# A change to a kernel

A Trainium2 kernel in raw Bass. Each change is traced through the code before it is run; then its result is given, and at the end why.

## The inputs

From the reference program:

~~~python
D_MODEL = 1024
BATCH = 1
SEQ = 1024
DEPTH = 1
D_PLE = 256
D_MIX = D_MODEL
ATTN_HEADS = 8
HEAD_DIM = 64
D_ATTN = ATTN_HEADS * HEAD_DIM
POOL_WINDOWS = (2, 4, 8, 16)
POOL_GROUPS = len(POOL_WINDOWS)
D_POOL = D_MIX - D_ATTN
POOL_CH = D_POOL // POOL_GROUPS
D_IN = 3 * D_ATTN + ATTN_HEADS + D_POOL
D_FF = int(math.ceil(8 * D_MODEL / 3 / 256) * 256)
Q_BLOCK = 128
RMS_EPS = 1e-6
DEPTH_2 = 2
CHUNK = 64
MEM_LEN = 256
MEM_HEADS = 4
MEM_W = MEM_HEADS * HEAD_DIM
MIX_W = D_MODEL
BR_W = MIX_W - MEM_W
A_HEADS = BR_W // HEAD_DIM
B_HEADS = BR_W // (2 * HEAD_DIM)
LORA_W = 64
LORA_A = 64
N_A = DEPTH_2 // 2
N_B = DEPTH_2 - N_A
A_SHIFT = 3 * BR_W + LORA_W + LORA_A
A_IN = A_SHIFT + BR_W + 2 * MEM_W
B_IN = 2 * BR_W + 2 * MEM_W
NORM_EPS = 1e-6
LNX_EPS = 64e-5
_drawn_inputs = setup_inputs
def setup_inputs(seed=0):
    out = dict(first_inputs(seed))
    for name, value in second_inputs(seed + 1).items():
        if name != "x":
            out[name + "_2"] = value
    return out
def setup_inputs(seed=0):
    import zlib
    import numpy as np
    out = dict(_drawn_inputs(seed))
    spreads = {}
    factors = {'mem_norm_2': 8.0,
     'a_w2_2': 8.398,
     'a_lnx_b_2': 13.529,
     'b_lam_k1_2': 4.654,
     'b_subln_2': 15.966,
     'a_a0_2': 6.11,
     'a_k_k_2': 6.032,
     'a_k_a_2': 4.831,
     'a_lnx_w_2': 4.992,
     'kv_norm_2': 3.589}
    for name, (base, spread) in spreads.items():
        noise = np.random.default_rng([zlib.crc32(name.encode()), seed]).standard_normal(out[name].shape)
        drawn = base * np.exp(spread * noise) if base else spread * noise
        out[name] = __import__('jax').numpy.asarray(drawn.astype(out[name].dtype))
    for name, factor in factors.items():
        out[name] = (out[name] * factor).astype(out[name].dtype)
    return out
~~~

## The kernel

This version passes the check below. Parts that the changes do not touch are left out, as marked.

~~~python
import itertools
import math
from contextlib import ExitStack
import numpy as np
import concourse.bass as bass
import concourse.mybir as mybir
F32 = mybir.dt.float32
F32R = mybir.dt.float32r
F16 = mybir.dt.float16
I32 = mybir.dt.int32
ALU = mybir.AluOpType
ACT = mybir.ActivationFunctionType
# ... lines 13 to 15 left out
S = 1024
KT = D // P
ST = S // P
HALF = 512
# ... lines 20 to 24 left out
ATT_W = ATT_H * HD
# ... lines 26 to 28 left out
FT = FF // P
PLE = 256
MEM = 256
MEM_W = 256
BR = 768
BT = BR // P
LORA = 64
LNX_EPS = 64e-5
CH = 64
# ... lines 38 to 48 left out
    def __init__(self, sem, table, first):
        self.sem, self.table, self.first, self.n = sem, table, first, 0
    def up(self, event, by=1):
        self.n += by
        assert not self.first or event not in self.table, event
        self.table[event] = self.n
        return self.sem, by
    def at(self, event):
        if self.first:
            return self.sem, self.table.get(event, 1)
        return self.sem, self.table[event]
# ... lines 60 to 71 left out
    def __init__(self, shared, name):
        self.shared, self.name = shared, name
    def up(self, event, by=1):
        return self.shared.up((self.name, event), by)
    def at(self, event):
        return self.shared.at((self.name, event))
class Signals:
    def __init__(self, nc, ctx, known):
        self.nc, self.ctx, self.known, self.by_name = nc, ctx, known, {}
        self.first = "built" not in known
# ... lines 82 to 94 left out
class Kernel:
    X, XH, XL, RING = 0, 8192, 16384, 24576
    SLOTS, SLOT = 4, 2048
    CONST = RING + SLOTS * SLOT
    F = CONST + 2432
    COLS = 53200
    R = F + 15360
    def __init__(self, nc, ctx, A, out, known):
# ... lines 103 to 105 left out
        self.pieces = {}
# ... lines 107 to 110 left out
        self.scratch = {n: nc.dram_tensor(n, shape, F32).ap() for n, shape in (
# ... lines 112 to 120 left out
        self.vec, at = {}, 0
# ... lines 122 to 129 left out
        self.up, self.upi, self.eye = self.const(CH), self.const(CH), self.const(CH)
# ... lines 131 to 184 left out
    def __init__(self, k):
        self.k, self.s, self.id = k, k.s, k.new_id()
# ... lines 187 to 190 left out
    def pe(self, pe):
        pass
# ... lines 193 to 200 left out
    def __init__(self, k, one=False):
        super().__init__(k)
        self.one = one
class Ring(Step):
    def __init__(self, k, slots):
        super().__init__(k)
        self.slots = tuple(slots)
# ... lines 208 to 240 left out
    def __init__(self, k, **events):
        super().__init__(k)
        self.events = events
    def wait(self, engine, name):
        for signal, event in self.events.get(name, ()):
# ... lines 246 to 248 left out
    def pe(self, pe):
        self.wait(pe, "pe")
# ... lines 251 to 257 left out
    def __init__(self, k, col, n):
        self.bufs, self.n = [k.at(col + j * HALF, HALF) for j in range(n)], 0
        self.had = [None] * n
# ... lines 261 to 266 left out
    def __init__(self, k):
        super().__init__(k)
        self.rows, self.gain = k.at(k.R, 2, P), k.at(k.F + 16384, D)
# ... lines 270 to 288 left out
    def __init__(self, k, begin):
        super().__init__(k)
        self.rows = begin.rows
# ... lines 292 to 307 left out
        at = k.R
# ... lines 309 to 362 left out
class VectorRows(Step):
    def __init__(self, k, begin):
        super().__init__(k)
        self.rows = begin.rows
    def sp(self, sp):
        k, s = self.k, self.s
        sp.wait_ge(*s.made.at("rows"))
        at = 0
        for name, n in VEC_ROWS:
# ... lines 372 to 374 left out
            done = 0
            while done < n:
                m = min(n - done, P - at % P)
                sp.dma_start(self.rows[at % P:at % P + m, at // P, :], v[done:done + m, :]).then_inc(*s.dma_vec.up((name, done), 16))
                at, done = at + m, done + m
class MoreRows(Step):
    def __init__(self, k, rows):
        super().__init__(k)
        self.rows = rows
# ... lines 384 to 389 left out
    def __init__(self, hi, lo, ready, by=HALF):
        self.hi, self.lo, self.ready, self.by, self.waited = hi, lo, ready, by, set()
# ... lines 392 to 398 left out
    def __init__(self, k, i, row, dma, junk, hi, lo, col, n_cols=D):
        super().__init__(k)
        self.i, self.row, self.dma, self.junk, self.hi, self.lo = i, row, dma, junk, hi, lo
        self.n = n_cols // P
        self.ss, self.r = col[:, 0:1], col[:, 1:2]
        self.bank, self.scaled = 4 + 2 * (i % 2), ("row_scaled", self.id)
# ... lines 405 to 412 left out
        act.activation(self.r, self.r, ACT.Exp, scale=-0.5).then_inc(*s.row_r.up(self.id))
# ... lines 414 to 418 left out
    def __init__(self, k, i, row, dma, junk, hi, lo, col, gain, before):
        super().__init__(k, i, row, dma, junk, hi, lo, col)
        self.gain, self.before, self.mean = gain, before, col[:, 2:3]
# ... lines 422 to 439 left out
    def __init__(self, k, row):
        super().__init__(k)
        self.row = row
# ... lines 443 to 445 left out
        name, event = row.scaled
# ... lines 447 to 453 left out
    def __init__(self, k, row):
        super().__init__(k)
        self.row = row
# ... lines 457 to 467 left out
    def __init__(self, k, stat, y, gain, gain_event, hn, row_hi, row_lo, x_events, y_free=None):
        self.k, self.s, self.id, self.stat, self.gain, self.gain_event, self.hn = k, k.s, k.new_id(), k.tok[:, stat], gain, gain_event, hn
        self.y, self.x_events = y, x_events
        self.y_free = y_free or (lambda j: [("row_added", (self.id, j - 4))] if j > 3 else [])
        self.rows = [NormedRow(k, self, j, row_hi, row_lo) for j in range(ST)] if hn else None
# ... lines 473 to 477 left out
    def __init__(self, k, of, j):
        super().__init__(k)
        self.of, self.j, self.stat = of, j, of.stat[:, j]
# ... lines 481 to 489 left out
    def __init__(self, k, of, j, events):
        super().__init__(k)
        self.of, self.j, self.events = of, j, events
    def dve(self, dve):
        k, s, of, j = self.k, self.s, self.of, self.j
        for name, event in self.events:
            dve.wait_ge(*s[name].at(event))
        for name, event in of.x_events(j):
# ... lines 498 to 502 left out
    def __init__(self, k, of, j, events):
        super().__init__(k)
        self.of, self.j, self.events, self.row = of, j, events, of.rows[j]
    def act(self, act):
        k, s, of, j = self.k, self.s, self.of, self.j
        for name, event in self.events:
# ... lines 509 to 521 left out
    def __init__(self, k, of, j, row_hi, row_lo):
        tok = slice(j * P, (j + 1) * P)
        self.id, self.n, self.bank = k.new_id(), KT, 4 + 2 * (j % 2)
        self.row, self.scaled = of.hn(j), ("row_normed", (of.id, j))
        self.hi, self.lo = row_hi[:, :, tok], row_lo[:, :, tok]
class FfnRow(Step):
    def __init__(self, k, of, j, p, junk):
        super().__init__(k)
        self.of, self.j, self.p, self.junk, self.stat = of, j, p, junk, of.stat[:, j]
# ... lines 531 to 538 left out
        name, event = of.gain_event
# ... lines 540 to 545 left out
def out_products(k, pieces, op, of):
    order = [(c, j) for first in (0, 4) for c in range(2) for j in range(first, first + 4)]
# ... lines 548 to 563 left out
def row_gain(k, n, at, row, events=()):
    return Dma(k, k.at(at, D), row.partition_broadcast(P), f"dma_gain{n % 2}", events)
class XRows:
    def __init__(self, k, of):
        self.id, self.hn = of.id, lambda j: k.x[:, j, :]
class Rsqrt(Step):
    def __init__(self, k, acc, out, bank, width, summed):
        super().__init__(k)
        self.acc, self.out, self.bank, self.width, self.summed = acc, out, bank, width, summed
        self.n = acc.shape[1]
    def pe(self, pe):
        k, s = self.k, self.s
        pe.wait_ge(*s.sq_added.at(self.summed))
        k.bank_free(pe, self.bank)
        pe.matmul(k.ps[:, self.bank, 0:self.n], k.ones, self.acc, start=True, stop=True).then_inc(*s.sq_total.up(self.id))
        k.free[self.bank] = ("step_act", (self.id, "ln"))
# ... lines 580 to 585 left out
        act.activation(self.out, self.out, ACT.Exp, scale=-0.5).then_inc(*s.rstd.up(self.id))
class SumSquares(Step):
    def __init__(self, k, tiles, acc, waits=()):
        super().__init__(k)
        self.tiles, self.acc, self.waits = tiles, acc, waits
        self.turns, self.squares = {}, k.sq_x
        self.summed = self.id, len(tiles) - 1
# ... lines 593 to 595 left out
    def act(self, act):
        s = self.s
        for name, event in self.waits:
            act.wait_ge(*s[name].at(event))
        for j, tile in enumerate(self.tiles):
            buf, was = self.turns[j] if j else (self.acc, None)
# ... lines 602 to 612 left out
    def __init__(self, k, src, nk, n, gain=None, only=None, hold=0):
        self.k, self.s, self.src, self.nk, self.n, self.gain = k, k.s, src, nk, n, gain
        self.only, self.hold = only, hold
# ... lines 616 to 619 left out
        k, at = self.k, slot
        self.slot, self.before = slot, before
# ... lines 622 to 630 left out
    def __init__(self, k, w):
        super().__init__(k)
        self.w = w
# ... lines 634 to 639 left out
    def __init__(self, k, w):
        super().__init__(k)
        self.w = w
# ... lines 643 to 648 left out
    def __init__(self, k, w):
        super().__init__(k)
        self.w = w
# ... lines 652 to 663 left out
    def __init__(self, k, w, x, evict, i, h=0, n=HALF, col=0):
# ... lines 665 to 667 left out
        self.span = slice(h * HALF, h * HALF + n)
        self.bank = k.next_bank()
        self.out = k.ps[:, self.bank, 0:n]
        w.last = self.id
# ... lines 672 to 703 left out
    def __init__(self, k, pieces, x, j, evict, n, c=0):
# ... lines 705 to 743 left out
    def __init__(self, k, of, units, act_later=False):
        super().__init__(k)
        self.of, self.at, self.weights, self.act_later = of, units, of.weights, act_later
        self.first, self.last = units[0] == 0, units[-1] == of.units() - 1
        self.paces = any(q in units for q in (0, of.units() // 2))
# ... lines 749 to 751 left out
    def pe(self, pe):
        self.of.pe(pe, self.at)
# ... lines 754 to 760 left out
    def __init__(self, k, dst, scale=1.0):
        self.k, self.s, self.dst, self.scale = k, k.s, dst, scale
# ... lines 763 to 779 left out
    def __init__(self, k, of):
        super().__init__(k, None)
        self.of = of
# ... lines 783 to 787 left out
        for name, event in of.y_free(j):
# ... lines 789 to 792 left out
        name, event = of.gain_event
# ... lines 794 to 796 left out
class EvictSigmoid(Evict):
    def __init__(self, k, e, bufs, bufs_free):
        super().__init__(k, None)
        self.e, self.bufs, self.bufs_free = e, bufs, bufs_free
        self.seq = []
# ... lines 802 to 805 left out
    def buf(self, st):
        return self.bufs[self.seq.index(st.id) % len(self.bufs)]
# ... lines 808 to 844 left out
    def __init__(self, k, dst, bias):
        super().__init__(k, dst)
        self.bias = bias
# ... lines 848 to 862 left out
    def __init__(self, k, dst, zt, dz, mu):
        super().__init__(k, dst)
        self.zt, self.dz, self.mu = zt, dz, mu
        self.seq = []
# ... lines 867 to 893 left out
class EvictStore(Evict):
    def __init__(self, k, bufs, row, count):
        super().__init__(k, None)
        self.bufs, self.row = bufs, row
        self.seq = count
# ... lines 899 to 902 left out
    def buf(self, st):
        return self.bufs[self.seq.index(st.id) % 2]
# ... lines 905 to 917 left out
class EvictGate(EvictStore):
    def __init__(self, k, bufs, gated, row, count):
        super().__init__(k, bufs, row, count)
        self.gated = gated
# ... lines 922 to 942 left out
    def sp(self, sp, st):
        s, n = self.s, self.seq.index(st.id)
        sp.wait_ge(*s.stage_gated.at(st.id))
        sp.dma_start(self.k.scratch["gates"][:, self.row + st.i, st.span], self.buf(st)).then_inc(*s[f"dma_stage{n % 2}"].up(st.id, 16))
class Gated(Step):
    def __init__(self, k, of):
        super().__init__(k)
        self.of = of
# ... lines 951 to 958 left out
class Forget(Step):
    def __init__(self, k, z, a, one, copied):
        super().__init__(k)
        self.z, self.a, self.one, self.copied = z, a, one, copied
# ... lines 963 to 968 left out
        act.activation(self.a, self.a, ACT.Exp, scale=-1.0).then_inc(*s.step_act.up("exp"))
# ... lines 970 to 980 left out
    def sp(self, sp):
        s = self.s
        sp.wait_ge(*s.step_dve.at("neg_c"))
        sp.dma_start(self.k.scratch["negc"], self.z).then_inc(*s.dma_misc.up("neg_c", 16))
        sp.wait_ge(*s.dma_misc.at("neg_c"))
class Pooling(Step):
    def __init__(self, k, u, sums, inv, pw, mix, copied):
        super().__init__(k)
        self.u, self.sums, self.inv, self.pw, self.mix, self.copied = u, sums, inv, pw, mix, copied
# ... lines 990 to 1001 left out
        for name, event in self.copied:
# ... lines 1003 to 1009 left out
    def group_dve(self, dve, g):
# ... lines 1011 to 1015 left out
        while step < win:
            to = bufs[0]
# ... lines 1018 to 1022 left out
        first, rest = slice(LEAD, LEAD + win), slice(LEAD + win, LEAD + S)
# ... lines 1024 to 1035 left out
    def __init__(self, k, of, g):
        super().__init__(k)
        self.of, self.g = of, g
# ... lines 1039 to 1042 left out
    def __init__(self, k, of, g):
        super().__init__(k)
        self.of, self.g, self.bank = of, g, 4 + 2 * (g % 2)
# ... lines 1046 to 1061 left out
class MixSplit(Step):
    def __init__(self, k, key, j, q, h, src, op, factor, waits):
        super().__init__(k)
        self.q, self.key, self.j, self.h, self.src, self.op, self.factor, self.waits = q, key or self.id, j, h, src, op, factor, waits
        self.span = slice(h * HALF, (h + 1) * HALF)
    def lo_on_pool(self, q):
        return q % 2 == 1
    def dve(self, dve):
        s, j, q, span = self.s, self.j, self.q, self.span
        if j is not None:
            for name, event in self.waits(j):
                dve.wait_ge(*s[name].at(event))
            if self.factor(j) is not None:
                dve.tensor_tensor(self.src[j][:, span], self.src[j][:, span], self.factor(j), ALU.mult).then_inc(*s.mixed.up((self.key, j)))
# ... lines 1076 to 1079 left out
    def act(self, act):
        s, j, span = self.s, self.j, self.span
        if j is not None:
# ... lines 1083 to 1087 left out
            act.copy(self.op.hi[j][:, span], self.src[j][:, span]).then_inc(*s.hi_of_x.up((self.key, j)))
    def pool(self, pool):
        s, q, span = self.s, self.q, self.span
# ... lines 1091 to 1102 left out
class EvictHidden(Evict):
    def __init__(self, k, at):
        super().__init__(k, None)
        self.g = k.at(at, 2, S)
        self.hi, self.lo = ([k.rounded(at + (b + q) * S, S) for q in range(2)] for b in (2, 4))
        self.down_done = {}
    def freed(self, st):
        return ("multiplied" if st.i % 2 else "silu_g"), (st.i // 2, st.h)
    def act(self, act, st):
# ... lines 1112 to 1119 left out
        else:
# ... lines 1121 to 1123 left out
            act.copy(self.hi[n % 2][:, st.span], g).then_inc(*s.g_hi.up((n, h)))
# ... lines 1125 to 1135 left out
    def __init__(self, k, ws, hidden, y, p, j, c, bank=None):
# ... lines 1137 to 1165 left out
    def __init__(self, k, rows, events):
        super().__init__(k)
        self.rows, self.events = rows, events
    def sp(self, sp):
        s = self.s
        for name, event in self.events:
            sp.wait_ge(*s[name].at(event))
        sp.dma_start(self.rows, self.k.A["p"].rearrange("l b s d -> (l b s) d").rearrange("(i p) d -> p i d", p=P)).then_inc(*s.dma_p.up("p", 16))
class PleTurn(Step):
    def __init__(self, k, rows, f, h, op, done):
        super().__init__(k)
        self.rows, self.f, self.h, self.op, self.done, self.bank = rows, f, h, op, done, 6 + f
        self.span = span_of(h)
# ... lines 1179 to 1186 left out
    def act(self, act):
        k, s = self.k, self.s
        act.wait_ge(*s.turn.at(self.id))
        act.wait_ge(*s.linear.at(self.done))
        act.copy(self.op.hi[self.f][:, self.span], k.ps[:, self.bank, :]).then_inc(*s.hi_of_x.up(self.id))
# ... lines 1192 to 1197 left out
    def __init__(self, k, out, src, name, events=()):
        super().__init__(k)
        self.out, self.src, self.name, self.events = out, src, name, events
# ... lines 1201 to 1204 left out
        for name, event in self.events:
            sp.wait_ge(*s[name].at(event))
        sp.dma_start(self.out, self.src).then_inc(*s[self.name].up(self.id, 16))
class Attention:
    def __init__(self, k, n, q, keys, v, out, sc, pt, on, nkeys, bias, diff=False, out_banks=2, ready=lambda i, iq: (), pairs=None):
# ... lines 1210 to 1223 left out
    def buf(self, iq, h):
        return (2 * iq + h) % 4
    def steps(self, fill, beside):
        part = lambda kind, t, *more: [kind(self.k, self, *divmod(t, ST), *more)]
        last = self.n * ST - 1
# ... lines 1229 to 1259 left out
    def steps_across(self, fill=lambda t, place: []):
        last = self.n * ST - 1
# ... lines 1262 to 1280 left out
        for first in range(0, nj, 4):
# ... lines 1282 to 1299 left out
    def __init__(self, k, of, i, iq):
        super().__init__(k)
        self.of, self.i, self.iq = of, i, iq
class Alone(Step):
    def __init__(self, k, step, engine):
        super().__init__(k)
        self.step, self.engine = step, engine
# ... lines 1307 to 1309 left out
    def pe(self, pe):
        if self.engine == "pe":
            self.step.pe(pe)
# ... lines 1313 to 1330 left out
        for name, event in of.ready(i, iq):
# ... lines 1332 to 1348 left out
    def __init__(self, k, of, i, iq, heads=(0, 1)):
        super().__init__(k, of, i, iq)
        self.heads = heads
# ... lines 1352 to 1368 left out
    def __init__(self, k, of, i, iq, heads=(0, 1)):
        super().__init__(k, of, i, iq)
        self.heads = heads
# ... lines 1372 to 1395 left out
class Values(AttentionStep):
    def __init__(self, k, of, i, iq, n):
        super().__init__(k, of, i, iq)
        g, w = of.groups(i, iq), of.heads
        self.turned, self.valued = g[n * w:n * w + w], g[n * w - w:n * w] if n else []
    def pe(self, pe):
        k, s, of, i, iq = self.k, self.s, self.of, self.i, self.iq
        for g, h, first, m in self.turned:
# ... lines 1404 to 1412 left out
    def values_across(self, pe):
        k, s, of, i, iq = self.k, self.s, self.of, self.i, self.iq
        _, _, first, m = self.valued[0]
# ... lines 1416 to 1418 left out
        for g, _, _, _ in self.valued:
# ... lines 1420 to 1429 left out
        for g, h, first, m in self.turned:
# ... lines 1431 to 1437 left out
        for g, h, first, m in self.turned:
# ... lines 1439 to 1444 left out
    def __init__(self, k, of, i, iq, n):
        super().__init__(k, of, i, iq)
        self.g, _, self.first, self.m = of.groups(i, iq)[n]
        self.bank = 4 + self.g % 2
# ... lines 1449 to 1458 left out
        k, s, of, first, m = self.k, self.s, self.of, self.first, self.m
# ... lines 1460 to 1466 left out
    def __init__(self, k, sub, means, sq, spread, gates, gate_events):
        self.k, self.sub, self.means, self.gate_events = k, sub, means, gate_events
        self.sq, self.spread, self.gates = ([k.at(at, 2 * P) for at in ats] for ats in (sq, spread, gates))
# ... lines 1470 to 1474 left out
        self.n, self.span = (i * ST + iq) // 2, slice((iq - 1) * P, (iq + 1) * P)
# ... lines 1476 to 1482 left out
        for g, _, _, _ in of.groups(i, iq - 1) + of.groups(i, iq)[:1]:
# ... lines 1484 to 1522 left out
        at = 4 * (2 * (iq - 1) % 16) + 2
# ... lines 1524 to 1526 left out
class PairMean(PairStep):
# ... lines 1528 to 1536 left out
    def sp(self, sp):
        k, s, of, n = self.k, self.s, self.of, self.n
        rows = k.scratch["pairs"][n]
        name, event = of.pairs.gate_events[n // 2]
# ... lines 1541 to 1543 left out
        sp.dma_start(self.gate, k.scratch["gates"][:, self.i, self.span]).then_inc(*s.dma_gate.up(n, 16))
# ... lines 1545 to 1587 left out
class ForgetBiasRows:
    def __init__(self, k, at, bufs):
        self.k, self.s = k, k.s
        self.cb, self.bb = k.at(at, 2, S), [k.at(b, S) for b in bufs]
        self.masked, self.made = None, set()
    def load(self, sp, i):
        sp.dma_start(self.cb, self.k.scratch["negc"][2 * i:2 * i + 2, :].partition_broadcast(P)).then_inc(*self.s.dma_cb.up(("cb", i), 16))
# ... lines 1595 to 1617 left out
    def __init__(self, k, bias, att):
        super().__init__(k)
        self.bias, self.att = bias, att
# ... lines 1621 to 1625 left out
    def __init__(self, k, strip):
        self.k, self.s, self.strip = k, k.s, strip
# ... lines 1628 to 1637 left out
class MemoryAttention:
# ... lines 1639 to 1653 left out
    def done(self):
        return [("turned_out", self.key(self.N - 1))], [("out_copied", self.key(self.N - 1))]
class MemoryScores(Step):
    def __init__(self, k, of, t):
        super().__init__(k)
        self.of, self.t = of, t
        self.i, self.iq = divmod(t, ST)
# ... lines 1661 to 1692 left out
    def __init__(self, k, of, t):
        super().__init__(k)
        self.of, self.t = of, t
# ... lines 1696 to 1721 left out
    def __init__(self, k, of, t):
        super().__init__(k)
        self.of, self.t = of, t
        self.i = t // ST
# ... lines 1726 to 1748 left out
    def __init__(self, k, of, t):
        super().__init__(k)
        self.of, self.t = of, t
        self.i, self.iq = divmod(t, ST)
    def pe(self, pe):
        k, s, of, t, b = self.k, self.s, self.of, self.t, 6 + self.t % 2
        pe.wait_ge(*s.scaled_out.at(of.key(t)))
        pe.transpose(k.ps[:, b, P:2 * P], of.on[:, t % 2, :], k.ident).then_inc(*s.turned_out.up(of.key(t)))
# ... lines 1757 to 1760 left out
class KeyNorms:
    def __init__(self, k, key, n2, sqs):
        self.k, self.key, self.n2, self.sqs = k, key, k.at(n2, S)[0:12], [k.at(at, S) for at in sqs]
# ... lines 1764 to 1767 left out
    def stored(self):
        return [(f"dma_kk{p % 2}", p) for p in (BT - 2, BT - 1)]
class KeyStep(Step):
    def __init__(self, k, of, p):
        super().__init__(k)
        self.of, self.p, self.sq = of, p, of.sqs[p % 2]
# ... lines 1774 to 1797 left out
        act.activation(n2, n2, ACT.Exp, scale=-0.5).then_inc(*s.step_act.up("n2_exp"))
# ... lines 1799 to 1803 left out
class KeySpread(KeyStep):
# ... lines 1805 to 1817 left out
            dve.wait_ge(*s[f"dma_kk{p % 2}"].at(p - 2))
        dve.scalar_tensor_tensor(self.sq, self.of.key[:, p, :], k.vec["a_k_k_2"][:, p:p + 1], k.banks(4 + 2 * (p % 2)),
                                 ALU.mult, ALU.mult).then_inc(*s.kk_normed.up(p))
    def sp(self, sp):
        s, p = self.s, self.p
        sp.wait_ge(*s.kk_normed.at(p))
# ... lines 1824 to 1864 stand in the diff
    def room(self, *shape, dtype=F32):
        shape = shape or (BT, CH)
        n = math.prod(shape)
        cols = n if dtype == F32 else n // 2
        room = next(r for r in self.rooms if r[0] + cols <= r[1])
        ap = self.k.at(room[0], cols)
# ... lines 1871 to 1882 left out
    def order(self, engine):
        out = []
        for m in range(-3, NCH):
            chunk = {"S": m, "A": m + 1, "P": m + 2, "B": m + 2, "E": m + 3, "L": m + 3}
            for c in self.ORDER[engine].split():
                if 0 <= chunk[c] < NCH and (c != "L" or chunk[c] % 2 == 0):
                    out.append(("I" if c in "AB" else c, chunk[c]))
        return out
    def first(self, engine):
        order = self.order(engine)
# ... lines 1893 to 1898 stand in the diff
            next(parts[part, m])
        if not begin:
            for (part, m), g in parts.items():
                assert next(g, None) is None, (part, m)
    def sp(self, sp):
        pass
    def pe(self, pe, begin=False):
        self.run_parts("PE", dict(L=lambda m: self.low_rank_pe(pe, m), E=lambda m: self.elementwise_pe(pe, m), P=lambda m: self.products_pe(pe, m),
                            I=lambda m: self.inverse_pe(pe, m), S=lambda m: self.state_pe(pe, m)), begin)
    def act(self, act, begin=False):
        self.run_parts("ACT", dict(L=lambda m: self.low_rank_act(act, m), E=lambda m: self.elementwise_act(act, m), P=lambda m: self.products_act(act, m),
# ... lines 1910 to 1919 stand in the diff
    def pool(self, pool, begin=False):
        self.run_parts("POOL", dict(L=lambda m: self.nothing(2), E=lambda m: self.elementwise_pool(pool, m), P=lambda m: self.products_pool(pool, m),
                            I=lambda m: self.nothing(13), S=lambda m: self.nothing(4)), begin)
    def nothing(self, n):
        for _ in range(n):
            yield
# ... lines 1926 to 1934 left out
        name, event = self.k.free[b]
# ... lines 1936 to 1953 left out
        k, s, first = self.k, self.s, self.low_rank_bank(m)
# ... lines 1955 to 1961 left out
    def low_rank_act(self, act, m):
        s = self.s
        for half in range(2):
            pairs = slice(3 * half, 3 * half + 3)
            for dst, to in (("tw", self.tw), ("ta", self.ta)):
                act.wait_ge(*s["biased_" + dst].at((m, half)))
                self.k.act_set = None
                act.activation(to[:, pairs], to[:, pairs], ACT.Tanh, scale=0.5).then_inc(*s.tanh.up((dst, m, half)))
# ... lines 1970 to 1973 left out
    def elementwise_pool(self, pool, m):
# ... lines 1975 to 1986 left out
        pool.wait_ge(*s.e_pinv.at(m))
        pool.tensor_tensor(self.kb, self.kp, self.pinv, ALU.mult).then_inc(*s.e_kb.up(m))
        yield
        yield
    def elementwise_act(self, act, m):
        s = self.s
# ... lines 1993 to 1998 stand in the diff
        act.activation(self.pinv, self.run, ACT.Exp, scale=-1.0).then_inc(*s.e_pinv.up(m))
        yield
        yield
        yield
        yield
    def elementwise_dve(self, dve, m):
# ... lines 2005 to 2011 stand in the diff
            dve.wait_ge(*s.e_kb.at(m - 1))
            dve.wait_ge(*s.e_pinv.at(m - 1))
        dve.tensor_scalar(self.ld, self.tw[:, :, of_pair], -0.5 * DECAY_C, -0.5 * DECAY_C, ALU.mult, ALU.add).then_inc(*s.step_dve.up(("ld", m)))
        dve.wait_ge(*s.step_dve.at(("ld", m)))
        dve.tensor_tensor_scan(self.run.rearrange(flat), self.reset.rearrange(flat), self.ld.rearrange(flat), 0.0,
                               ALU.mult, ALU.add).then_inc(*s.e_run.up(m))
        yield
        dve.wait_ge(*s.tanh.at(("ta", m - m % 2, 1)))
        dve.scalar_tensor_tensor(self.kp, rate, -1.0, self.half_k_a, ALU.add, ALU.mult).then_inc(*s.step_dve.up(("kp", m)))
# ... lines 2021 to 2024 left out
        dve.scalar_tensor_tensor(self.nb, rate, 1.0, kk, ALU.add, ALU.mult).then_inc(*s.e_nb.up(m))
# ... lines 2026 to 2031 left out
        dve.tensor_tensor(self.ar_e[:, :, 1, :], rC, self.pc[:, :, 1:CH + 1], ALU.mult).then_inc(*s.e_ar.up(m))
        dve.wait_ge(*s.e_pinv.at(m))
        dve.wait_ge(*s.e_nb.at(m))
        dve.scalar_tensor_tensor(self.bb, self.nb, -0.5, self.pinv, ALU.mult, ALU.mult).then_inc(*s.e_bb.up(m))
# ... lines 2036 to 2089 left out
        self.split_levels(dve, m, 1, 6)
        yield
        yield
        yield
    def split_levels(self, dve, m, first, end):
# ... lines 2095 to 2100 stand in the diff
        i = m % 2
        pool.wait_ge(*s.e_ar.at(m))
        pool.wait_ge(*s.e_pc.at(m))
        if m > 1:
            pool.wait_ge(*s.s_y.at(m - 2))
            pool.wait_ge(*s.state.at(m - 2))
        pool.tensor_copy(self.ar[i], self.ar_e)
        pool.tensor_copy(self.pt[i], self.pc[:, :, CH:CH + 1]).then_inc(*s.ar_copied.up(m))
# ... lines 2109 to 2112 left out
    def products_act(self, act, m):
# ... lines 2114 to 2118 left out
        act.copy(self.l16, self.lr[i][:, :, 0:CH]).then_inc(*s.inv_l.up(m))
# ... lines 2120 to 2126 left out
    def inverse_pe(self, pe, m):
        k, s, i = self.k, self.s, m % 2
        b, bt = 4 + 2 * i, 5 + 2 * i
        x16, xt16, w16, eyes = self.x16[i], self.xt16[i], self.w16[i], over_pairs(k.eye16)
# ... lines 2131 to 2136 left out
        for lev in range(1, 6):
# ... lines 2138 to 2147 left out
            self.heads(pe, b, BT, CH, [(xt16, w16)]).then_inc(*s.i_x.up((m, lev)))
            self.heads(pe, bt, BT, CH, [(w16, xt16)], keep=lev == 5).then_inc(*s.i_xt.up((m, lev)))
# ... lines 2150 to 2158 left out
        self.heads(pe, bt, BT, CH, [(self.r16[i], xt16)], onto=True).then_inc(*s.i_fix.up(m))
        k.free[bt] = ("inv", m)
        yield
    def inverse_dve(self, dve, m):
# ... lines 2163 to 2171 left out
        for lev in range(1, 6):
            dve.wait_ge(*s.i_w.at((m, lev)))
            dve.tensor_tensor(self.w16[i], self.bank(b), eyes, ALU.add).then_inc(*s.inv_w.up((m, lev)))
# ... lines 2175 to 2177 left out
        dve.tensor_tensor(self.r16[i], self.bank(b), self.z[i], ALU.subtract).then_inc(*s.inv_rest.up(m))
# ... lines 2179 to 2224 left out
    def state_act(self, act, m):
# ... lines 2226 to 2234 left out
        act.copy(self.rkv[0][:, :, m * CH:(m + 1) * CH], self.bank(3)).then_inc(*s.y.up(m))
# ... lines 2236 to 2247 left out
class HeadNorm:
    def __init__(self, k, y, bonus, centre):
        self.k, self.y, self.bonus, self.cmat = k, y, bonus, centre
        self.banks = [[2, 3, 4, 5, 6, 7], [2, 3, 4, 5, 2, 3]]
        self.var = [[0, 1], [6, 7]]
    def begin(self, h, pairs):
# ... lines 2254 to 2256 left out
    def done(self, h, p):
        return "step_dve", ("headed", h, p)
class NormStep(Step):
    def __init__(self, of, h, pairs):
        super().__init__(of.k)
        self.of, self.h, self.pairs = of, h, pairs
        self.span = slice(h * HALF, (h + 1) * HALF)
    def sq(self, p):
        return self.k.at(self.k.XH + p * S + self.h * HALF, HALF)
class HeadCentre(NormStep):
    def pe(self, pe):
        k, s, of, h = self.k, self.s, self.of, self.h
        for p in self.pairs:
            b = of.banks[h][p]
            k.bank_free(pe, b)
            pe.matmul(k.ps[:, b, :], of.cmat, of.y[:, p, self.span], start=True, stop=True).then_inc(*s.head_mean.up((h, p)))
# ... lines 2273 to 2279 left out
class HeadScale(NormStep):
# ... lines 2281 to 2297 left out
    def dve(self, dve):
# ... lines 2299 to 2304 left out
        for p in self.pairs:
            y = of.y[:, p, self.span]
            dve.wait_ge(*s.step_dve.at(("head", h, p)))
            dve.scalar_tensor_tensor(y, y, k.vec["a_lnx_b_2"][:, p:p + 1], of.bonus[:, p, self.span],
                                     ALU.add, ALU.add).then_inc(*s.step_dve.up(("headed", h, p)))
class FirstLowRank(Step):
    def __init__(self, k, rwkv):
# ... lines 2312 to 2317 stand in the diff
    def dve(self, dve):
        self.rwkv.dve(dve, begin=True)
    def pool(self, pool):
        self.rwkv.pool(pool, begin=True)
class RwkvSetup(Step):
    def __init__(self, k, rwkv):
        super().__init__(k)
        self.wa2 = rwkv.wa2
    def sp(self, sp):
# ... lines 2327 to 2334 stand in the diff
        self.reset, self.centre = reset, centre
    def dve(self, dve):
        k, s = self.k, self.s
        dve.tensor_tensor(self.centre, k.ident, k.block64, ALU.subtract)
        dve.memset(self.reset, 1.0).then_inc(*s.step_dve.up("reset"))
        dve.wait_ge(*s.step_dve.at("reset"))
        dve.memset(self.reset[:, :, 0:1], 0.0)
class LambdaRows(Step):
    def __init__(self, k, at):
        super().__init__(k)
        self.lam = [k.at(at + 64 * j, HD) for j in range(4)]
# ... lines 2346 to 2350 left out
    def __init__(self, k, rows, at, dist):
        super().__init__(k)
        self.lam = rows.lam
        self.e = [k.at(at + 256 + j, 1) for j in range(3)]
        self.dist = dist
# ... lines 2356 to 2381 left out
class LoraTanh(Step):
    def __init__(self, k, lora, last):
        super().__init__(k)
        self.lora, self.last = lora, last
    def act(self, act):
        act.wait_ge(*self.s.shifted.at(self.last))
        self.k.act_set = None
        act.activation(self.lora, self.lora, ACT.Tanh).then_inc(*self.s.step_act.up("lora"))
# ... lines 2390 to 2405 left out
        for at, steps in extra:
# ... lines 2407 to 2418 left out
def mixer(k):
    A, F, X, V = k.A, k.F, k.X, k.vec
    w_in, w_out = flat(A["w_in"]), flat(A["w_out"])
    x_rows = A["x"].rearrange("b s d -> (b s) d")
    q, key, v = k.at(F, 4, S), k.at(F + 4096, 4, S), k.at(F + 8192, ST, ATT_W)
# ... lines 2424 to 2426 left out
    begin = Begin(k)
# ... lines 2428 to 2442 left out
    pieces = token_pieces(k, w_in, 2 * ATT_W, ATT_W, None, room)
# ... lines 2444 to 2477 left out
    yield After(k, pool=x_read)
# ... lines 2479 to 2490 left out
    for layer in range(2):
        g, w, to = V["mem_norm_2"][:, layer * KT:(layer + 1) * KT], A["w_mem_kv_2"][layer], kv[layer]
        ev = Evict(k, lambda i, to=to: to[:, i * MEM:(i + 1) * MEM])
        kv_prods += [Product(k, columns(k, w, i * P, gain=g), mop, ev, i, 0, MEM) for i in range(2)]
        pieces = token_pieces(k, w, MEM_W, MEM_W, g)
# ... lines 2496 to 2501 left out
    pieces = [token_pieces(k, w_out, c * HALF, HALF, gains, only, hold) for c, only, hold in ((0, base, 0), (1, (*ext, F + 12288), 2))]
# ... lines 2503 to 2513 left out
    stored = [st.event() for st in k.kv_stored]
# ... lines 2515 to 2518 left out
def feed_forward(k):
    A, F, V = k.A, k.F, k.vec
# ... lines 2521 to 2524 left out
    x, late, last = k.xs, k.late, FT // 2 - 1
    down = []
    done = [("linear", k.out_done)]
    gain_rows = [row_gain(k, 1, F + 14336, A["g_ffn_post"].rearrange("l d -> (l d)"), done), row_gain(k, 0, F + 16384, A["g_ple"].rearrange("l d -> (l d)"))]
    for p in range(FT // 2):
        ids = [4 * p + j for j in range(4)]
        ws = {i: columns(k, w[i % 2], i // 2 * P, gain=V["g_ffn_pre"]) for i in ids}
        order = front(ids) if p == 0 else [(i, h) for i in ids for h in range(2)]
# ... lines 2533 to 2548 left out
    pieces = [Weights(k, w_ple[:, :, c * HALF:(c + 1) * HALF], 2, HALF) for c in range(2)]
# ... lines 2550 to 2556 left out
    after = {}
# ... lines 2558 to 2568 left out
    yield After(k, sp=[("linear", emb[-1].id)])
    yield Ring(k, base + ext + (F + 10240, F + 12288))
    gate = EvictSigmoid(k, e, k.halves(F + 16384), (e.id, ST - 1, 1))
    pieces = [token_pieces(k, flat(A["w_ple_gate"]), c * HALF, HALF, hold=2 - 2 * c) for c in range(2)]
# ... lines 2573 to 2585 left out
def layer_a(k):
    A, F, X, V = k.A, k.F, k.X, k.vec
    w_in = flat(A["a_w_in_2"])
    r, key, v, lora = k.at(X, BT, S), k.at(F, BT, S), k.at(F + 8192, BT, S), k.at(F + 16384, S)
# ... lines 2590 to 2602 left out
    order = front(range(len(jobs)))
    ws = [columns(k, w_in, col, gain=gain) for col, _, _ in jobs]
    main = [Product(k, ws[t], x, jobs[t][1], jobs[t][2], h) for t, h in order]
    k.product_banks = 4
    of = {(jobs[t][1], jobs[t][2], h): main[n].id for n, (t, h) in enumerate(order)}
    kept = [st.event() for st in k.keep]
    fetch = Dma(k, mem_kv, k.scratch["memkv"][0].rearrange("p (a b) -> p a b", a=4), "dma_x0", kept + [k.kv_stored[0].event()])
    memory = MemoryAttention(k, lambda i: q_mem[:, i, :], lambda i, h: ("copied_dve", of[ev_m, i, h]), mem_kv, fetch.event(),
# ... lines 2611 to 2623 stand in the diff
    slots_read = [("linear", main[last - 1].id)]
    yield from weave(main, *late, (8, [After(k, dve=kept), fetch]), *slots_at(11, memory.slots()),
# ... lines 2626 to 2633 stand in the diff
def gates_fetch(k, h, events):
    return Dma(k, k.at(k.XL, KT, S)[:, :, span_of(h)], k.scratch["gates"][:, :, span_of(h)], f"dma_x{2 + h}", events)
def finish_layer_a(k, stored, norm, fetch):
    A, F, X, V = k.A, k.F, k.X, k.vec
    mix, gates, tiles = k.at(X, KT, S), k.at(k.XL, KT, S), (6, 7, *range(BT))
    fetch = [fetch, gates_fetch(k, 1, stored)]
# ... lines 2640 to 2644 left out
    pieces = [token_pieces(k, A["w_out_2"][0], c * HALF, HALF, None, only, hold) for c, only, hold in ((0, base, 0), (1, (*ext, F + 8192), 0))]
# ... lines 2646 to 2664 left out
    yield from [fetch[1], gain_row, norm.begin(0, range(BT)), Prepare(k, one=True), *one[:2], Prepare(k, one=True)]
# ... lines 2666 to 2671 left out
def layer_b(k):
    A, F, X, V = k.A, k.F, k.X, k.vec
    w_in, w_kv = flat(A["b_w_in_2"]), A["w_kv_2"]
    q, key, v = k.at(X, BT, S), k.at(F, BT, S), k.at(F + 8192, ST, BR)
# ... lines 2676 to 2682 left out
    order = front(range(len(jobs)))
# ... lines 2684 to 2686 left out
    for col, n in ((0, HALF), (HALF, BR - HALF)):
        pieces = token_pieces(k, w_kv, BR + col, n, kvn)
# ... lines 2689 to 2705 left out
    yield from weave(main, (0, [After(k, sp=free, act=free, dve=free + memory.done()[0], pool=free), rows]), (4, [lam]))
# ... lines 2707 to 2714 left out
    stored = {(ev is gates[1], i, st.h): (f"dma_stage{st.h}", st.id) for (_, ev, i), two in zip(jobs, zip(prods[::2], prods[1::2])) for st in two}
# ... lines 2716 to 2723 left out
def finish_layer_b(k, att, fill, stored, x_read):
    A, F, X = k.A, k.F, k.X
    mix, last = k.at(X, KT, S), (att.n - 1, ST - 1)
# ... lines 2727 to 2729 left out
    unused = [[("scored", (att.id, 4, ST - 1, h)) for h in range(2)], [("valued", (att.id, *last))]]
# ... lines 2731 to 2737 left out
    early, mid = (*k.ring[:2], F, F + 2048), (*k.ring[2:], F + 4096, F + 12288)
    pieces = [token_pieces(k, A["w_out_2"][1], c * HALF, HALF, None, only) for c, only in ((0, early), (1, mid))]
# ... lines 2740 to 2750 left out
    to = k.out.rearrange("b s d -> (b s) d")
# ... lines 2752 to 2763 left out
    for _, steps in late:
        yield from steps
    yield After(k, sp=[out[j].event() for j in range(4, ST)])
# ... lines 2767 to 2786 left out
def with_weights(k, steps):
    pieces, uses = [], {}
# ... lines 2789 to 2798 left out
    slots, ends, before = {}, {}, {i: [] for i in range(len(steps) + 1)}
    at, there = 1, ()
    for w in pieces:
        begin, end = uses[w.id]
# ... lines 2803 to 2807 left out
        at = max([at, ends[slot]] + [b + 1 for b in busy if b < begin])
# ... lines 2809 to 2859 left out
def kernel(**inputs):
# ... lines 2861 to 2866 left out
    for _ in range(2):
        nc = _bacc.Bacc("TRN2", target_bir_lowering=False, num_devices=1)
        A = {n: nc.dram_tensor(f"in_{n}", arrays[f"in_{n}"].shape, _mybir.dt.float32, kind="ExternalInput").ap()
# ... lines 2870 to 2874 left out
~~~

## The check

Each version is built for the chip and then run in the instruction-level simulator with its race detector on. The run must end, and the outputs must be finite and agree with the reference within bounds. A version can fail by a data race, a semaphore race, a deadlock, NaN or inf, wrong values, a read of memory that it has not written, or a refusal by the build. The simulator fills memory that was never written with NaN and refuses most reads of bytes that still belong to an earlier tile.

## Change 1, to the kernel above

~~~diff
--- before.py
+++ after.py
@@ -1824,41 +1824,44 @@
         sp.dma_start(self.k.scratch["kkn"][:, p, :], self.sq).then_inc(*s[f"dma_kk{p % 2}"].up(p, 16))
 class KeyFetch(Step):
     SPANS = {0: slice(0, P), 2: slice(P, HALF), 8: slice(HALF, S)}
-    def __init__(self, k, kkn, events):
-        super().__init__(k)
-        self.kkn, self.events = kkn, events
+    def __init__(self, k, rwkv, pieces, events):
+        super().__init__(k)
+        self.rwkv, self.pieces, self.events = rwkv, pieces, events
     def sp(self, sp):
         s = self.s
         for name, event in self.events:
             sp.wait_ge(*s[name].at(event))
-        for m, span in self.SPANS.items():
-            sp.dma_start(self.kkn[:, :, span], self.k.scratch["kkn"][:, :, span]).then_inc(*s[f"dma_kkn{m}"].up(m, 16))
+        for m in self.pieces:
+            span = self.SPANS[m]
+            to = self.rwkv.kkn[:, :, span] if m else self.rwkv.kkn_first
+            sp.dma_start(to, self.k.scratch["kkn"][:, :, span]).then_inc(*s[f"dma_kkn{m}"].up(m, 16))
 class Rwkv(Step):
-    def __init__(self, k, rkv, lora, first, rooms, kkn_at):
-        super().__init__(k)
+    def __init__(self, k, rkv, lora, first, rooms, kkn_at, reset_at, staged):
+        super().__init__(k)
+        self.staged, self.reset = staged, k.at(reset_at, BT, CH)
         self.rkv, self.lora = rkv, lora
         self.rooms, self.parts = [list(first)], {}
         buf = self.room
         self.kkn = k.at(kkn_at, BT, S)
         self.wa2 = buf(1, BR)[:, 0, :]
-        self.tw, self.ta = (buf(BT, 2 * CH) for _ in range(2))
+        self.tw, self.ta, self.kkn_first = (buf(BT, 2 * CH) for _ in range(3))
+        self.ld, self.run, self.l16 = buf(), buf(), buf(BT, CH, dtype=F16)
+        self.half_of_k_a = buf(BT, 1)[:, :, 0]
         self.rooms += [list(room) for room in rooms]
         self.ar, self.ak = ([buf(*sh) for _ in range(2)] for sh in ((BT, 2, CH), (BT, 2 * CH)))
         lr = buf(2 * BT, 2 * CH)
         self.lr = [lr[:, i * BT:(i + 1) * BT, :] for i in range(2)]
         self.ar_e = buf(BT, 2, CH)
-        self.reset = buf()
-        self.ld, self.run, self.pinv = buf(), buf(), buf()
+        self.pinv = buf()
         self.kp, self.nb, self.rk = buf(), buf(), buf()
         self.bb, self.kb, self.vc = buf(), buf(), buf()
         self.vt, self.kt, self.bt, self.xt = ([buf() for _ in range(2)] for _ in range(4))
         self.z = [buf() for _ in range(2)]
         self.x16, self.xt16, self.w16 = ([buf(BT, CH, dtype=F16) for _ in range(2)] for _ in range(3))
-        self.l16, self.r16 = buf(BT, CH, dtype=F16), self.w16
+        self.r16 = self.w16
         self.levels16 = [buf(6, BT * CH, dtype=F16).rearrange("p l (a b) -> p l a b", a=BT) for _ in range(2)]
         self.rhs, self.g, self.st = buf(), buf(), buf()
         self.pc, self.pt = buf(BT, CH + 1), [buf(BT, 1) for _ in range(2)]
-        self.half_of_k_a = buf(BT, 1)[:, :, 0]
         self.half_k_a, self.r_k = over_tokens(self.half_of_k_a, CH), over_tokens(k.vec["a_r_k_2"], CH)
         self.m3 = over_pairs(k.at(k.up_col, 2 * CH), 3)
         self.arf = self.ar_e.rearrange("p a b c -> p a (b c)")
@@ -1893,6 +1896,9 @@
         return max(i for i, item in enumerate(order) if item == ("L", 0)) + 1 if engine != "POOL" else 0
     def run_parts(self, engine, make, begin):
         parts, order, n = self.parts.setdefault(engine, {}), self.order(engine), self.first(engine)
+        if engine == "DVE":
+            order.insert(n, order.pop(order.index(("E", 0), n)))
+            n += 1
         for part, m in order[:n] if begin else order[n:]:
             if (part, m) not in parts:
                 parts[part, m] = make[part](m)
@@ -1910,10 +1916,11 @@
                             I=lambda m: self.inverse_act(act, m), S=lambda m: self.state_act(act, m)), begin)
     def dve(self, dve, begin=False):
         k, s = self.k, self.s
-        if not begin:
-            dve.memset(self.pc, 1.0).then_inc(*s.step_dve.up("pc"))
+        if begin:
             dve.tensor_scalar(self.half_of_k_a, k.vec["a_k_a_2"], 0.5, None, ALU.mult).then_inc(*s.step_dve.up("half_k_a"))
             dve.wait_ge(*s.step_dve.at("half_k_a"))
+        else:
+            dve.memset(self.pc, 1.0).then_inc(*s.step_dve.up("pc"))
             dve.memset(self.st, 0.0).then_inc(*s.state.up(-1))
         self.run_parts("DVE", dict(L=lambda m: self.low_rank_dve(dve, m), E=lambda m: self.elementwise_dve(dve, m), P=lambda m: self.products_dve(dve, m),
                             I=lambda m: self.inverse_dve(dve, m), S=lambda m: self.state_dve(dve, m)), begin)
@@ -1993,6 +2000,8 @@
         act.wait_ge(*s.e_run.at(m))
         if m:
             act.wait_ge(*s.ar_copied.at(m - 1))
+        else:
+            act.wait_ge(*s.step_dve.at("pc"))
         act.activation(self.pc[:, :, 1:CH + 1], self.run, ACT.Exp).then_inc(*s.e_pc.up(m))
         if m:
             act.wait_ge(*s.e_kb.at(m - 1))
@@ -2005,7 +2014,7 @@
         s = self.s
         rC, kC, vC = self.chunk(m)
         of_pair = slice((m % 2) * CH, (m % 2 + 1) * CH)
-        kk, rate = self.kkn[:, :, m * CH:(m + 1) * CH], self.ta[:, :, of_pair]
+        kk, rate = (self.kkn_first if m < 2 else self.kkn)[:, :, m * CH:(m + 1) * CH], self.ta[:, :, of_pair]
         flat = "p a b -> p (a b)"
         dve.wait_ge(*s.tanh.at(("tw", m - m % 2, 1)))
         if m:
@@ -2095,6 +2104,9 @@
         shape = (P, end - first, BT, CH)
         of_pair = self.l16.unsqueeze(1).broadcast_to(shape)
         mask = self.k.masks16[:, first:end].unsqueeze(2).broadcast_to(shape)
+        if m == 1:
+            for name, event in self.staged:
+                dve.wait_ge(*self.s[name].at(event))
         dve.tensor_tensor(self.levels16[m % 2][:, first:end], of_pair, mask, ALU.mult).then_inc(*self.s.levels.up((m, first)))
     def products_pool(self, pool, m):
         k, s = self.k, self.s
@@ -2312,6 +2324,7 @@
         super().__init__(k)
         self.rwkv = rwkv
     def pe(self, pe):
+        pe.wait_ge(*self.s.dma_lora.at("a2"))
         self.rwkv.pe(pe, begin=True)
     def act(self, act):
         self.rwkv.act(act, begin=True)
@@ -2327,8 +2340,6 @@
         s, A = self.s, self.k.A
         sp.dma_start(self.wa2[0:LORA, :], A["a_w2_2"].rearrange("l a b -> (l a) b")).then_inc(*s.dma_lora.up("w2", 16))
         sp.dma_start(self.wa2[LORA:P, :], A["a_a2_2"].rearrange("l a b -> (l a) b")).then_inc(*s.dma_lora.up("a2", 16))
-    def pe(self, pe):
-        pe.wait_ge(*self.s.dma_lora.at("a2"))
 class Reset(Step):
     def __init__(self, k, reset, centre):
         super().__init__(k)
@@ -2611,13 +2622,13 @@
                              lambda i, iq: k.at(X + (6 + i) * S, S)[:, iq * P:(iq + 1) * P], X + 3072)
     shifted = [("shifted", of[z, 5, 1])]
     early, last = k.RING + 2 * k.SLOT, order.index((len(jobs) - 2, 0))
-    rooms = ((k.XH, k.XL), (k.XL + 6144 + HALF, k.XL + 7168), (k.XL + 7168 + HALF, early), (early + 2304, k.CONST),
-             (F + 6144, F + 8192), (F + 14336, F + 16384), (F + 17536, F + 18000))
-    rwkv = Rwkv(k, (r, key, v), lora, (early, early + 2304), rooms, k.XL)
+    rooms = ((k.XH, k.XL), (k.XL + 6144 + HALF, k.XL + 7168), (k.XL + 7168 + HALF, early),
+             (F + 6144, F + 8192), (F + 14336, F + 16384))
     norms = KeyNorms(k, key, F + 6144, (F + 7168, F + 15360))
     stored = [(f"dma_stage{j}", main[j - 2].id) for j in range(2)]
     done = [("linear", main[-1].id)]
-    unused = stored + done + norms.stored()
+    rwkv = Rwkv(k, (r, key, v), lora, (early, k.CONST), rooms, k.XL, F + 17536, stored)
+    unused = done + norms.stored()
     rwkv.fills_ring, centre = True, k.at(F + 17408, P)
     end = Join(k)
     end.fills_ring = True
@@ -2626,8 +2637,8 @@
                      (30, [After(k, dve=memory.done()[0])]), (32, [LoraTanh(k, lora[0:LORA, :], of[z, 18, 1])]),
                      (order.index((21, 0)), [After(k, act=shifted, dve=shifted)]), *norms.steps(order.index((21, 0)) + 2),
                      (last, [Ring(k, k.ring[:2])]), (last + 2, [After(k, sp=slots_read, act=slots_read, dve=slots_read), RwkvSetup(k, rwkv)]),
-                     (last + 3, [FirstLowRank(k, rwkv)]))
-    yield from [KeyFetch(k, rwkv.kkn, done + norms.stored()), After(k, act=unused, dve=unused, pool=unused), Reset(k, rwkv.reset, centre), rwkv]
+                     (last + 3, [KeyFetch(k, rwkv, (0,), norms.stored()), Reset(k, rwkv.reset, centre), FirstLowRank(k, rwkv)]))
+    yield from [KeyFetch(k, rwkv, (2, 8), done), After(k, act=unused, dve=unused, pool=unused), rwkv]
     fetch = gates_fetch(k, 0, stored + [("e_bb", NCH // 2 - 1)])
     yield from [fetch, end]
     yield from finish_layer_a(k, stored, HeadNorm(k, r, v, centre), fetch)
~~~

### Trace

1. Hunks in order.
 - `KeyFetch` takes `rwkv` and `pieces`. Piece 0 goes to `kkn_first`, the others to `kkn`.
 - `Rwkv.__init__`: `reset` sits at `reset_at`. `kkn_first`, `ld`, `run`, `l16` and `half_of_k_a` move into the first room.
 - `run_parts`: on DVE one ("E", 0) item joins the begin phase.
 - `Rwkv.dve`: `half_of_k_a` is set in begin, `pc` and `st` afterwards.
 - `elementwise_act`: a new wait on `step_dve` "pc" for m = 0.
 - `elementwise_dve`: `kk` comes from `kkn_first` for m < 2.
 - `split_levels`: waits on `staged` when m is 1.
 - `FirstLowRank.pe` takes the `dma_lora` wait that `RwkvSetup.pe` loses.
 - `layer_a`: rooms shrink, `stored` leaves `unused`, and `KeyFetch` piece 0 and `Reset` move to `last + 3`.

2. First room. `early` = 24576 + 4096 = 28672 and `CONST` = 32768, so there are 4096 columns. `wa2` 768, `tw`, `ta` and `kkn_first` 2304, `ld` and `run` 768, `l16` 192, `half_of_k_a` 6: the sum is 4038, with 58 left. It fits.

3. Other rooms: 8192, 512, 4608, 2048 and 2048 columns, filled first-fit by `next(r for r in self.rooms if r[0] + cols <= r[1])`.
 - `ar` 1536, `ak` 1536, `lr` 1536, `ar_e` 768, `pinv` 384 and six of 384 total 8064 of 8192.
 - One `vt` goes to the 512 room. Seven of 384, two `z` and six fp16 of 192 give 2688 + 768 + 1152 = 4608, exactly full.
 - `levels16[0]` takes 1152 of F+6144, and `levels16[1]` takes F+14336 to F+15488.
 - `rhs` and `g` fill the first of these to 1920. `st` takes F+15488 to F+15872, and `pc` (390) ends at F+16262.
 - Each `pt` (6) lands in the 58 left over. Everything printed fits.
 - `reset` covers F+17536 to F+17920, and F+18000 = 53200 = `COLS`. It is inside.

4. Are ring slots 2 and 3 still being read when the first room is written? `After(k, sp=slots_read, act=slots_read, dve=slots_read)` stands at `last + 2`, before `KeyFetch`, `Reset` and `FirstLowRank`, and `Ring(k, k.ring[:2])` at `last` confines later weights to slots 0 and 1. The begin writes to the room come from SP (`wa2`, `kkn_first`), ACT (`tanh` on `tw`, `ta`) and DVE (`tw`, `ta`, `half_of_k_a`, `ld`, `run`), and all three engines wait. Pool's `pt` copy follows `pool=unused`, which holds `done`. The old range already reached 256 columns into slot 3, so freeing that slot is not new. Closed.

5. Does the early E(0) touch XH, which products still read? `next(parts[part, m])` runs one item, and `elementwise_dve` runs from the tanh wait through `ld` and the scan into `run`, then meets `yield`. So only `ld`, `run`, `tw` and `reset` are used. `kp`, `nb` and `ar_e` in XH come in the later call, after `dve=unused`. At m = -3 only E and L have chunk 0, so the pop and insert stay within that opening stretch. The number of `next` calls per generator is unchanged, so the exhaustion assert still holds. The tanh it needs is all in ACT's begin, which runs through the last ("L", 0). Closed without a cycle.

6. Is `reset` complete before the scan on the same engine? The second memset, `dve.memset(self.reset[:, :, 0:1], 0.0)`, increments nothing. The Trainium skill warns that VectorE program order alone does not make a read after write safe. Next in DVE's stream comes the `half_k_a` tensor_scalar, then `dve.wait_ge(*s.step_dve.at("half_k_a"))`. VectorE is stated to be strict FIFO, and that wait needs a later instruction to finish. The `ld` wait follows as well. The removed `memset(self.pc, 1.0)` is not needed for this ordering. Closed.

7. Can ACT's exponential into `pc` collide with DVE's memset of 1.0? Formerly `e_run(0)` implied the memset had run. Now `e_run(0)` rises in begin, before the memset. The added `act.wait_ge(*s.step_dve.at("pc"))` replaces that order, and the memset is issued before DVE's remaining parts, none of which must run first. The printed `step_dve` increments all sit on DVE, so the count is in one engine's order. Later chunks follow through the same ACT stream. Closed.

8. `kkn_first`: shape (6, 128) against `slice(0, P)` of scratch, 128 by 128. For m = 0 `kk` is columns 0 to 64, for m = 1 columns 64 to 128. From m = 2 the slice at 128 onward falls in `kkn`, filled by spans 128:512 (piece 2) and 512:1024 (piece 8). The name `dma_kkn0` is still raised with event 0. The DVE waits on `dma_kkn` lie in the omitted lines around `nb`; the spans and keys they would use are unchanged.

9. Source order for piece 0: SP waits on `norms.stored()`, the last of each `dma_kk` parity. The DRAM rows are then complete. Could SP wait for its own unissued DMA? `*norms.steps(order.index((21, 0)) + 2)` starts well before `last + 3`, but its spacing is omitted. With 29 jobs the start is near position 44 and `last + 3` near 57. The printed text shows no later placement, so this stays a residual risk.

10. Pieces 2 and 8 write `kkn` at XL after SP waits on `done`. The norms wait dropped there was already met earlier on the same SP stream. XL's product readers are finished. Closed.

11. Removing `stored` from `unused`: which buffers overlap the staging buffers? Their address is omitted. The relocated waits guard only `levels16[1]`, at F+14336, whose first write is DVE's `split_levels` for m = 1, and the wait stands directly before that write. The `sq` buffers at F+7168 and F+15360 remain covered by `norms.stored()`. If the staging pair is F+14336 to F+15360, nothing else of the recurrence lies there: `st` starts at F+15488. `gates_fetch` keeps its own `stored`. Consistent, though not provable.

12. `centre` and `reset` at F+17408 to F+17920 are now written before `done`. `lora` ends at F+17408. DVE has already waited `shifted` at job 21 and the memory attention at 30. No printed reader holds that range. `FirstLowRank.pe` still waits on "a2" before its first product with `wa2`.

13. Weighing: sizes close exactly, moved reads have writers, and displaced orderings have replacement waits. The riskiest new access is the early scan through `reset` into a ring slot, closed by the `slots_read` wait and the `half_k_a` wait. The unseen norm spacing (a hang) and staging address (a race) remain as possibilities only. The forecast is that it passes.

Verdict before the run: it passes the check (chance of passing: 80 in 100).

### Result

The version passed the check.

## Why change 1 passed

A near version failed with a data race:

~~~text
RaceCondition: Single-core race (core 0)
WRITE(sb_49) without proper synchronization with prior op WRITE(sb_49) which is DVE instruction #1276, but this WRITE is only synchronized with DVE instructions through #1275.
Prior Instruction I-27414 : DVE Memset wait:S[s_dma_kk1]>=48 out=[dt.float32@sb_49_set+51072:[[53200, 128], [1, 390]]] mode=Const constant=1065353216  update:S[s_step_dve]++1
Current Instruction I-22657 : ACT Activation wait:S[s_e_run]>=1 out=[dt.float32@sb_49_set+51073:[[53200, 128], [65, 6], [1, 64]]] in=[dt.float32@sb_49_set+32128:[[53200, 128], [1, 384]], 0, 1, 0] func=ActivationFunctionType.Exp  update:S[s_e_pc]++1
~~~

From that version to this one:

~~~diff
--- before.py
+++ after.py
@@ -2001,4 +2001,6 @@
         if m:
             act.wait_ge(*s.ar_copied.at(m - 1))
+        else:
+            act.wait_ge(*s.step_dve.at("pc"))
         act.activation(self.pc[:, :, 1:CH + 1], self.run, ACT.Exp).then_inc(*s.e_pc.up(m))
         if m:
~~~

The change runs chunk 0's first part of `elementwise_dve` inside the begin phase, so `e_run` for chunk 0 now rises before DVE issues `dve.memset(self.pc, 1.0)`. Before the change that memset stood ahead of every DVE part after begin, E(0) included, so ACT's wait on `e_run` also implied that `pc` had been set. The code now replaces that order with `act.wait_ge(*s.step_dve.at("pc"))` in the `else` branch for m = 0, directly before the exponential into `self.pc[:, :, 1:CH + 1]`.

The near version lacks only those two lines. Its message names the pair: a DVE Memset of 390 columns at 51072 (the size of `pc`, 6 by 65) with constant 1065353216, which is the bit pattern of 1.0, and an ACT Exp at 51073 in a 6 by 64 pattern with row step 65. ACT waited only for `S[s_e_run]>=1`, which synchronised it with DVE through #1275, while the memset is #1276. A late memset could overwrite the exponentials with 1.0.

The rule comes from the message and the code: two writes of the same bytes by different engines need a semaphore path from the first one's completion. Here that path is the memset's own `step_dve` increment.

The trace in hindsight. The forecast was right. Step 7 decided it: it names the lost implication through `e_run` and the line that restores it, which is the near version's fault. The arithmetic of step 3 holds. It has `levels16[0]` "takes 1152 of F+6144", and 6 × 384 fp16 elements are 1152 columns; "`rhs` and `g` fill the first of these to 1920" also holds, and `pc` at F+15872 agrees with the message (35200 + 15872 = 51072). A slip is in step 8, whose "128 by 128" leaves out the pair axis: the scratch slice is 128 by 6 by 128, which matches `kkn_first`, so its conclusion stands. Step 9 rested on the omitted spacing of the norm steps and an inferred job count, step 11 on the unprinted staging address, step 8 on omitted `dma_kkn` waits, and step 12 on printed readers only; the pass settles those doubts for the checker, not for a chip.

To carry over. When part of one engine's work is moved ahead of an initialising write, check every other engine that relied on a later semaphore of that work to imply the write, and require a wait that covers the write's completion, such as one on the write's own increment.
